# A change to a kernel

A Trainium2 kernel in Tile for eight cores. Each change is traced through the code before it is run; then its result is given, and at the end why.

## The inputs

From the reference program:

~~~python
D_MODEL = 1024
BATCH = 1
SEQ = 2048
DEPTH = 2
CTX_LEN = 256
GRID_W = 64
Q_BLOCK = 128
ROPE_THETA = 10000.0
EPS = 1e-6
MLA_HEADS = 6
MLA_Q_RANK = 256
MLA_KV_RANK = 128
MLA_NOPE = 64
MLA_ROPE = 32
MLA_V = 64
MLA_WIDTH = MLA_HEADS * MLA_V
GQA_HEADS = 6
GQA_KV_HEADS = 2
GQA_HEAD_DIM = 64
GQA_WIDTH = GQA_HEADS * GQA_HEAD_DIM
CONV_CH = 256
CONV_K = 31
MIX_WIDTH = MLA_WIDTH + GQA_WIDTH + CONV_CH
L_MLA_KV = 0
L_MLA_KR = L_MLA_KV + MLA_KV_RANK
L_GQA_K = L_MLA_KR + MLA_ROPE
L_GQA_V = L_GQA_K + GQA_KV_HEADS * GQA_HEAD_DIM
KV_COLS = L_GQA_V + GQA_KV_HEADS * GQA_HEAD_DIM
OFF_MLA_Q = 0
OFF_KV = OFF_MLA_Q + MLA_Q_RANK
OFF_GQA_Q = OFF_KV + KV_COLS
OFF_CONV = OFF_GQA_Q + GQA_WIDTH
OFF_GATE = OFF_CONV + 2 * CONV_CH
IN_COLS = OFF_GATE + MIX_WIDTH
kernel_name = "hybrid_mla_gqa_conformer_dit"
_drawn_inputs = setup_float32
def setup_float32(seed: int = 0) -> dict:
    key = jax.random.key(0)
    ks = jax.random.split(key, 24)
    f32 = jnp.float32
    nrm = lambda k, shape, s: jax.random.normal(k, shape, f32) * s
    L, D = DEPTH, D_MODEL
    return {
        'x': nrm(ks[0], (BATCH, SEQ, D), 1.0),
        'c': nrm(ks[1], (BATCH, D), 1.0),
        'ctx': nrm(ks[2], (BATCH, CTX_LEN, D), 1.0),
        'c_ctx': nrm(ks[3], (D,), 1.0),
        'norm_w': 1.0 + nrm(ks[4], (L, D), 0.05),
        'w_mod': nrm(ks[5], (L, D, 3 * D), 0.5 * D ** -0.5),
        'b_mod': nrm(ks[6], (L, 3 * D), 0.02),
        'w_in': nrm(ks[7], (L, D, IN_COLS), D ** -0.5),
        'mla_q_norm': 1.0 + nrm(ks[8], (L, MLA_Q_RANK), 0.05),
        'mla_w_uq': nrm(ks[9], (L, MLA_Q_RANK, MLA_HEADS * (MLA_NOPE + MLA_ROPE)), MLA_Q_RANK ** -0.5),
        'mla_kv_norm': 1.0 + nrm(ks[10], (L, MLA_KV_RANK), 0.05),
        'mla_w_ukv': nrm(ks[11], (L, MLA_KV_RANK, MLA_HEADS * (MLA_NOPE + MLA_V)), MLA_KV_RANK ** -0.5),
        'gqa_q_norm': 1.0 + nrm(ks[12], (L, GQA_HEAD_DIM), 0.05),
        'gqa_k_norm': 1.0 + nrm(ks[13], (L, GQA_HEAD_DIM), 0.05),
        'conv_dw_w': nrm(ks[14], (L, CONV_K, CONV_CH), CONV_K ** -0.5),
        'conv_dw_b': nrm(ks[15], (L, CONV_CH), 0.02),
        'conv_ln_w': 1.0 + nrm(ks[16], (L, CONV_CH), 0.05),
        'conv_ln_b': nrm(ks[17], (L, CONV_CH), 0.02),
        'conv_pw_w': nrm(ks[18], (L, CONV_CH, CONV_CH), CONV_CH ** -0.5),
        'conv_pw_b': nrm(ks[19], (L, CONV_CH), 0.02),
        'w_out': nrm(ks[20], (L, MIX_WIDTH, D), MIX_WIDTH ** -0.5),
        'final_norm_w': 1.0 + nrm(ks[21], (D,), 0.05),
    }
def setup_float32(seed=0):
    import zlib
    import numpy as np
    out = dict(_drawn_inputs(seed))
    spreads = {}
    factors = {'ctx': 8.0,
     'c_ctx': 7.48,
     'norm_w': 8.0,
     'b_mod': 6.087,
     'mla_q_norm': 8.0,
     'mla_w_uq': 4.122,
     'mla_kv_norm': 8.0,
     'gqa_q_norm': 8.0,
     'gqa_k_norm': 8.0,
     'conv_dw_b': 8.0,
     'conv_ln_w': 8.0,
     'conv_ln_b': 8.0,
     'conv_pw_b': 8.0}
    for name, (base, spread) in spreads.items():
        noise = np.random.default_rng([zlib.crc32(name.encode()), seed]).standard_normal(out[name].shape)
        drawn = base * np.exp(spread * noise) if base else spread * noise
        out[name] = __import__('jax').numpy.asarray(drawn.astype(out[name].dtype))
    for name, factor in factors.items():
        out[name] = (out[name] * factor).astype(out[name].dtype)
    return out
def setup_inputs():
    return {k: jnp.asarray(v).astype(jnp.bfloat16) for k, v in setup_float32(0).items()}
~~~

## The kernel

This version passes the check below. Parts that the changes do not touch are left out, as marked.

~~~python
import numpy as np
import concourse.bass as bass
from concourse import mybir
from concourse.masks import make_identity
F32, F16, BF16 = mybir.dt.float32, mybir.dt.float16, mybir.dt.bfloat16
AF, ALU, AX = mybir.ActivationFunctionType, mybir.AluOpType, mybir.AxisListType
ALL = ("core_a", "core_b", "hbm")
GROUPS = [list(range(8))]
EPS = 1e-6
KONE = 64.0
def input_shard_spec():
    return {
        "x": (None, ALL, None),
        "ctx": (None, ALL, None),
        "w_mod": (None, None, ALL),
    }
def _rope_tables():
    tab = np.zeros((8, 3, 128, 192), np.float32)
    def cs(dim, row, col):
        half = dim // 4
        fr = 10000.0 ** (-np.arange(half, dtype=np.float64) / half)
        ar, ac = row[:, None] * fr[None], col[:, None] * fr[None]
        c = np.concatenate([np.cos(ar), np.cos(ar), np.cos(ac), np.cos(ac)], 1)
        s = np.concatenate([-np.sin(ar), np.sin(ar), -np.sin(ac), np.sin(ac)], 1)
        return c, s
# ... lines 26 to 35 left out
TILES = [(0, 128), (128, 128), (256, 32)]
def kernel(tc, ins, outs):
    nc = tc.nc
    out = outs[0]
    V, S, P, T, SY = nc.vector, nc.scalar, nc.gpsimd, nc.tensor, nc.sync
    pid = nc.partition_id()
    from contextlib import ExitStack
    es = ExitStack()
    with es:
        cst = es.enter_context(tc.sbuf_pool(name="cst", bufs=1))
        wp = es.enter_context(tc.sbuf_pool(name="wp", bufs=1))
        st = es.enter_context(tc.sbuf_pool(name="st", bufs=2))
        kp = es.enter_context(tc.sbuf_pool(name="kp", bufs=2))
        dr = es.enter_context(tc.tile_pool(name="dr", bufs=1, space=bass.MemoryType.DRAM))
        pp = es.enter_context(tc.psum_pool(name="pp", bufs=2))
        cnt = [0]
        def ps_mm(dtype=F32, free=512):
            cnt[0] += 1
            return pp.tile([128, free], dtype, name=f"mm{cnt[0]}", tag="mm", bufs=3)
        def ps_st():
            cnt[0] += 1
            return pp.tile([128, 512], F32, name=f"st{cnt[0]}", tag="st", bufs=3)
        def ps_o(dtype=F32, free=512):
            cnt[0] += 1
            return pp.tile([128, free], dtype, name=f"po{cnt[0]}", tag="po", bufs=2)
        SLOT = {}
        for nm in ("xhat", "xb0", "xb1", "xb2", "gb0", "gb1", "ob"):
            SLOT[nm] = ("big4", 4096, 3)
        for nm in ("kv", "sq", "qb", "sqq", "q32", "ropeA", "ropeB", "gq", "gk", "h32", "otmp", "cx", "c32", "z", "junk", "ccv"):
            SLOT[nm] = ("mid", 2560, 8)
        for nm in ("th", "zz", "scp"):
            SLOT[nm] = ("sm", 1280, 5)
        for nm in ("h0", "h1", "KS0", "KS1", "pt", "diag"):
            SLOT[nm] = ("A", 4608, 6)
        def stage():
            cnt[0] += 1
            t = kp.tile([128, 2304], F16, name=f"stg{cnt[0]}", tag="kt", bufs=5)
            return [t[:, q * 768:(q + 1) * 768].rearrange("p (h d) -> p h d", h=6) for q in range(2)]
        SLOT["fw"] = ("big4", 4096, 3)
        def stile(shape, dtype, tag, bufs=None):
            cnt[0] += 1
            if tag in SLOT:
                slot, size, bufs = SLOT[tag]
                es_ = mybir.dt.size(dtype)
                free = int(np.prod(shape[1:]))
                t = st.tile([128, size // es_], dtype, name=f"{tag}{cnt[0]}", tag=slot, bufs=bufs)
                v = t[0:shape[0], 0:free]
                if len(shape) == 3:
                    v = v.rearrange("p (a b) -> p a b", b=shape[2])
                return v
            return st.tile(shape, dtype, name=f"{tag}{cnt[0]}", tag=tag, bufs=bufs)
        id32 = cst.tile([128, 128], F32, name="id32")
        id16 = cst.tile([128, 128], F16, name="id16")
        idb = cst.tile([128, 128], BF16, name="idb")
        make_identity(nc, id32[:])
        V.tensor_copy(id16[:], id32[:])
        V.tensor_copy(idb[:], id32[:])
        mhalf = cst.tile([128, 16], F32, name="mhalf")
        V.memset(mhalf[:], -0.5)
        vec = cst.tile([102, 128], BF16, name="vec")
        row = {}
        at = 0
        for nm, n in (("c", 8), ("c_ctx", 8), ("norm_w", 16), ("b_mod", 48), ("mla_q_norm", 4),
                      ("mla_kv_norm", 2), ("conv_dw_b", 4), ("conv_ln_w", 4), ("conv_ln_b", 4), ("conv_pw_b", 4)):
# ... lines 100 to 104 left out
        dww = cst.tile([124, 128], BF16, name="dww")
        S.dma_start(out=dww[:], in_=ins["conv_dw_w"][:, :, :].flatten().rearrange("(r p) -> r p", p=128))
        wmt = wp.tile([128, 8, 1024], BF16, name="wmt", tag="w_out", bufs=1)
# ... lines 108 to 110 left out
        x = [cst.tile([n, 1024], F32, name=f"x{i}") for i, (o, n) in enumerate(TILES)]
        xb = [stile([n, 1024], BF16, f"xb{i}", bufs=1) for i, (o, n) in enumerate(TILES)]
        SY.dma_start(out=xb[0][:], in_=ins["x"][0, 0:128, :])
        SY.dma_start(out=xb[1][:], in_=ins["x"][0, 128:256, :])
        SY.dma_start(out=xb[2][:], in_=ins["ctx"][0, :, :])
        WG = ((256, 672), (1056, 1184, 1312, 1440), (1184, 1312, 1440, 1568), (0, 256), (672, 1056),
              (1568, 1952), (1952, 2336), (2336, 2592))
        def load_weights(l):
            src = ins["w_in"][l, :, :].rearrange("(k p) n -> p k n", p=128)
            wmap = {}
            def load_in(gs):
                for gi in gs:
                    g = WG[gi]
                    w = wp.tile([128, 8, 416], BF16, name=f"w{l}_{gi}", tag="w_in", bufs=3)
                    at_ = 0
                    for a, b in zip(g[::2], g[1::2]):
                        SY.dma_start(out=w[:, :, at_:at_ + b - a], in_=src[:, :, a:b])
                        wmap[a, b] = (w, at_ - a)
                        at_ += b - a
            def get(k, a, b):
                for (x0, x1), (w, sh) in wmap.items():
                    if x0 <= a and b <= x1:
                        return w[:, k, a + sh:b + sh]
                assert 0, (a, b)
            load_in((0, 1, 2))
            uq = wp.tile([128, 2, 576], BF16, name=f"uq{l}", tag="uq", bufs=1)
            SY.dma_start(out=uq[:], in_=ins["mla_w_uq"][l, :, :].rearrange("(k p) n -> p k n", p=128))
            ukv = wp.tile([128, 768], BF16, name=f"ukv{l}", tag="ukv", bufs=1)
            SY.dma_start(out=ukv[:], in_=ins["mla_w_ukv"][l, :, :])
            load_in((3, 4, 5, 6, 7))
            pw = wp.tile([128, 2, 256], BF16, name=f"pw{l}", tag="pw", bufs=2)
            SY.dma_start(out=pw[:], in_=ins["conv_pw_w"][l, :, :].rearrange("(k p) n -> p k n", p=128))
            return get, uq, ukv, pw
        def load_wout(l):
            wo = wp.tile([128, 8, 1024], BF16, name=f"wo{l}", tag="w_out", bufs=1)
            SY.dma_start(out=wo[:], in_=ins["w_out"][l, :, :].rearrange("(k p) n -> p k n", p=128))
            return wo
        wts = load_weights(0)
        rope = cst.tile([128, 3, 192], F32, name="rope")
        rtab = nc.inline_tensor(_rope_tables(), name="rope_tab")
        P.dma_start(out=rope[:], in_=rtab[bass.ds(pid * 3, 3), :, :].rearrange("t p f -> p t f"))
        gqw = cst.tile([128, 2, 2, 64], BF16, name="gqw")
        for j, nm in enumerate(("gqa_q_norm", "gqa_k_norm")):
# ... lines 154 to 156 left out
        VT = cst.tile([128, 102], F32, name="VT")
# ... lines 158 to 160 left out
        DWT = cst.tile([128, 2, 31, 2], F32, name="DWT")
# ... lines 162 to 165 left out
        th = cst.tile([128, 16], F32, name="cth")
        S.activation(th[:], cc, AF.Tanh, scale=0.5)
        sc = cst.tile([128, 16], F32, name="csc")
        V.scalar_tensor_tensor(sc[:], th[:], 1.0, cc, op0=ALU.add, op1=ALU.mult)
        V.tensor_scalar(sc[:], sc[:], 0.5, None, op0=ALU.mult)
        s4 = cst.tile([128, 8, 4], F16, name="s4")
# ... lines 172 to 174 left out
        modS = cst.tile([128, 3, 2, 2], F32, name="modS")
        modR = cst.tile([128, 8, 12], F32, name="modR")
# ... lines 177 to 186 left out
        def allgather(dst, src, pattern):
            with tc.collective(replica_groups=GROUPS, shared_outs=[dst], sems=1) as cc_:
                (recv,) = cc_.sems
                inc = cc_.remote_dma_broadcast_einops(dst, src, remote_sem=recv, repeat=pattern)
                cc_.wait_inc(recv, inc, acquire=[dst])
        allgather(modR[:], modS[:].rearrange("p j l s -> p (j l s)"), "R p f -> S p R f")
        MB = cst.tile([128, 24, 2, 2], F32, name="MB")
# ... lines 194 to 197 left out
        G = cst.tile([128, 2, 2, 8], F32, name="G")
# ... lines 199 to 203 left out
        def gate_bcast(l, s):
            gb = stile([128, 1024], F32, f"gb{s}", bufs=1)
            for hh in range(2):
                pg = ps_mm()
                for j in range(4):
                    gc = stile([128, 128], F32, "gcol")
                    V.tensor_copy(gc[:], MB[:, 16 + hh * 4 + j, l, s:s + 1].broadcast_to([128, 128]))
                    T.matmul(pg[:, j * 128:(j + 1) * 128], gc[:], id32[:], start=True, stop=True)
                S.copy(gb[:, hh * 512:(hh + 1) * 512], pg[:])
            return gb
        def rstd_of(ss, n, w, scale):
            ms = stile([128, 8], F32, "ms")
            rs = stile([128, 8], F32, "rs", bufs=6)
            P.tensor_scalar(ms[0:n, 0:w], ss, scale, EPS, op0=ALU.mult, op1=ALU.add)
            P.tensor_tensor(rs[0:n, 0:w], ms[0:n, 0:w], mhalf[0:n, 0:w], op=ALU.pow)
            return rs[0:n, 0:w]
        negX = [cst.tile([128, 97], F16, name=f"negX{i}") for i in range(4)]
        for z in negX:
            P.memset(z[:], 0.0)
        nx = [0]
        HR = cst.tile([128, 10, 120], F16, name="HR")
        P.memset(HR[:], 0.0)
        def layer(l, wts):
            w, uq, ukv, pw = wts
            last = l == 1
            hilo = l == 0
            parts = 2 if hilo else 1
            hh = [stile([128, 8, 288], F16, f"h{i}", bufs=1) for i in range(parts)]
            xhs = []
            for i, (o, n) in enumerate(TILES):
                junk = stile([128, 1024], BF16, "junk", bufs=1)
                ss = stile([128, 1], F32, "ss", bufs=3)
                S.activation(junk[0:n, :], x[i][:], AF.Square, accum_out=ss[0:n, :])
                rs = rstd_of(ss[0:n, :], n, 1, 1.0 / 1024)
                xh = stile([128, 1024], F32, "xhat")
                V.tensor_scalar(xh[0:n, :], x[i][:], rs, None, op0=ALU.mult)
                xhs.append(xh)
            for k in range(8):
                pt = ps_mm()
                for i, (o, n) in enumerate(TILES):
                    T.transpose(pt[:, o:o + n], xhs[i][0:n, k * 128:(k + 1) * 128], id32[0:n, 0:n])
# ... lines 245 to 269 left out
            def do_rope(src, n, nh, d, ct, stb, tag):
                A = stile([128, 6, 64], F32, "ropeA")
                B = stile([128, 6, 64], F32, "ropeB")
                Av, Bv = A[0:n, 0:nh, 0:d], B[0:n, 0:nh, 0:d]
                ctb = ct.unsqueeze(1).broadcast_to([n, nh, d])
                V.tensor_tensor(Av, src, ctb, op=ALU.mult)
                f = d // 4
                sv = src.rearrange("p h (a q f) -> p h a q f", a=2, q=2)
                bv = B[0:n, 0:nh, 0:d].rearrange("p h (a q f) -> p h a q f", a=2, q=2)
                tv = stb.rearrange("p (a q f) -> p a q f", a=2, q=2)
                for q in range(2):
                    V.tensor_tensor(bv[:, :, :, q, :], sv[:, :, :, 1 - q, :],
                                    tv[:, :, q, :].unsqueeze(1).broadcast_to([n, nh, 2, f]), op=ALU.mult)
                V.tensor_tensor(Av, Av, Bv, op=ALU.add)
                return Av
            def inproj(ps, o, n, a, b, k_parts):
                for k in range(8):
                    for q in range(k_parts):
                        T.matmul(ps, hh[q][:, k, o:o + n], w(k, a, b), start=(k == 0 and q == 0),
                                 stop=(k == 7 and q == k_parts - 1))
            def normT(src, n, nk, rs, grow, gscale, res):
# ... lines 291 to 306 left out
                res.extend([chi, clo][0:parts])
                yield
            def split(dst, src, sl):
                S.copy(dst[0][sl], src)
                if hilo:
                    V.tensor_tensor(dst[1][sl], src, dst[0][sl], op=ALU.subtract)
            def heads_T(stg, dst, n, o, h0, nh, rows):
                for q in range(parts):
                    r = rows[q]
                    pt = ps_o(F16, 1024)
                    for h in range(nh):
                        T.transpose(pt[0:r, h * n:(h + 1) * n], stg[q][0:n, h, 0:r], id16[0:n, 0:n])
                    (S.copy if q == 0 else V.tensor_copy)(dst[q][0:r, h0:h0 + nh, o:o + n],
                                                          pt[0:r, 0:nh * n].rearrange("p (h n) -> p h n", h=nh))
            def interleave(gens):
                gens = list(gens)
                while gens:
                    for g in list(gens):
                        try:
                            next(g)
                        except StopIteration:
                            gens.remove(g)
            KS = [stile([97, 8, 288], F16, f"KS{i}", bufs=1) for i in range(parts)]
            VS = stile([128, 2, 8, 65], F16, "VS", bufs=1)
            VCt = stile([32, 8, 65], F16, "VCt", bufs=1)
            VCS = stile([16, 2, 8, 65], F16, "VCS", bufs=1)
            P.memset(VS[:, :, :, 64:65], 1.0)
            P.memset(VCt[:, :, 64:65], 1.0)
            def kv_chain(i):
                o, n = TILES[i]
                ps = ps_mm()
                inproj(ps[0:n, 0:416], o, n, 256, 672, parts)
                kv = stile([128, 416], F32, "kv")
                S.copy(kv[0:n, :], ps[0:n, 0:416])
                yield
                sq = stile([128, 416], F32, "sq")
                ss = stile([128, 8], F32, "kss", bufs=3)
                V.tensor_tensor(sq[0:n, 0:288], kv[0:n, 0:288], kv[0:n, 0:288], op=ALU.mult)
                V.tensor_reduce(ss[0:n, 0:1], sq[0:n, 0:128], axis=AX.X, op=ALU.add)
                V.tensor_reduce(ss[0:n, 1:3], sq[0:n, 160:288].rearrange("p (g d) -> p g d", g=2), axis=AX.X, op=ALU.add)
                V.tensor_scalar(ss[0:n, 1:3], ss[0:n, 1:3], 2.0, None, op0=ALU.mult)
                rs = rstd_of(ss[0:n, 0:3], n, 3, 1.0 / 128)
                yield
                ct = []
                yield from normT(kv[0:n, 0:128], n, 1, rs[:, 0:1], row["mla_kv_norm"] + l, 1.0, ct)
                pks = []
                for g in range(2):
                    pk = ps_mm()
                    for q in range(parts):
                        T.matmul(pk[0:n, 0:384], ct[q][:, 0, 0:n], ukv[:, g * 384:(g + 1) * 384], start=(q == 0), stop=(q == parts - 1))
                    pks.append(pk[0:n, 0:384].rearrange("p (h d) -> p h d", h=3))
                vdst = VS[:, i, :, :] if i < 2 else VCt[:]
                stg = stage()
                P.memset(stg[0][0:n, :, 96:97], KONE)
                for g in range(2):
                    split(stg, pks[g][:, :, 0:64], (slice(0, n), slice(g * 3, g * 3 + 3), slice(0, 64)))
                    S.copy(vdst[:, g * 3:g * 3 + 3, 0:64], pks[g][:, :, 64:128])
                P.tensor_copy(vdst[:, 6:8, 0:64], kv[0:n, 288:416].rearrange("p (g d) -> p g d", g=2))
                kr = do_rope(kv[0:n, 128:160].unsqueeze(1), n, 1, 32, rope[0:n, i, 0:32], rope[0:n, i, 32:64], "kr")
                split(stg, kr.broadcast_to([n, 6, 32]), (slice(0, n), slice(0, 6), slice(64, 96)))
                yield
                heads_T(stg, KS, n, o, 0, 6, (97, 96))
                yield
                stg = stage()
                P.memset(stg[0][0:n, 0:2, 64:96], 0.0)
                P.memset(stg[0][0:n, 0:2, 96:97], KONE)
                gk = stile([128, 2, 64], F32, "gk")
                V.tensor_tensor(gk[0:n], kv[0:n, 160:288].rearrange("p (g d) -> p g d", g=2),
                                rs[:, 1:3].unsqueeze(2).broadcast_to([n, 2, 64]), op=ALU.mult)
                gr = do_rope(gk[0:n], n, 2, 64, Ck[0:n, i, 0, :], Ck[0:n, i, 1, :], "gk")
                split(stg, gr, (slice(0, n), slice(0, 2), slice(0, 64)))
                yield
                heads_T(stg, KS, n, o, 6, 2, (97, 64))
            if hilo:
                P.memset(KS[1][64:97, 6:8, :], 0.0)
                P.memset(KS[1][96:97, :, :], 0.0)
            interleave(kv_chain(i) for i in range(3))
            SY.dma_start(out=VCS[:, 0, :, :], in_=VCt[0:16])
            SY.dma_start(out=VCS[:, 1, :, :], in_=VCt[16:32])
            KD = [dr.tile([97, 8, 8 * 288], F16, name=f"KD{l}_{q}") for q in range(parts)]
            VX = cst.tile([128, 8, 1040], F16, name=f"VX{l}", tag="VX")
            VC = cst.tile([128, 1040], F16, name=f"VC{l}", tag="VC")
            for q in range(parts):
                allgather(KD[q][:, :, :], KS[q][:].rearrange("p h t -> p (h t)"), "R p f -> S p R f")
            allgather(VX[:], VS[:].rearrange("p a h d -> p (a h d)"), "R p f -> S p R f")
            allgather(VC[:], VCS[:].rearrange("p a h d -> p (a h d)"), "R p f -> S (R p) f")
            ntok = 256 if last else 288
            YC = stile([128, 2, 348], F16, "YC", bufs=1)
            if not last:
                P.memset(YC[:], 0.0)
            HB = stile([128, 2, 4, 15], F16, "HB", bufs=1)
            if last:
                P.memset(HB[:], 0.0)
            def chmajor(ps, a):
                for k in range(8):
                    T.matmul(ps, w(k, a, a + 128), hh[0][:, k, 0:ntok], start=(k == 0), stop=(k == 7))
            for c in range(2):
                pa, pg = ps_st(), ps_st()
# ... lines 405 to 418 left out
            def gates(j):
                pg = ps_st()
                chmajor(pg[:, 0:ntok], 1568 + j * 128)
                th = stile([128, 288], F32, "th")
                S.activation(th[:, 0:ntok], pg[:, 0:ntok], AF.Tanh, scale=0.5)
                V.scalar_tensor_tensor(gT[:, j, 0:ntok], th[:, 0:ntok], 1.0, pg[:, 0:ntok], op0=ALU.add, op1=ALU.mult)
            QS = [stile([128, 12, 288], F16, f"QS{i}", bufs=1) for i in range(parts)]
            def q_chain(i):
                o, n = TILES[i]
                qb = stile([128, 640], F32, "qb")
                for a, b, w0 in ((0, 256, 0), (256, 640, 416)):
                    ps = ps_mm()
                    inproj(ps[0:n, 0:b - a], o, n, a + w0, b + w0, parts)
                    S.copy(qb[0:n, a:b], ps[0:n, 0:b - a])
                yield
                sq = stile([128, 640], F32, "sqq", bufs=1)
                ss = stile([128, 8], F32, "kss", bufs=3)
                V.tensor_tensor(sq[0:n, :], qb[0:n, :], qb[0:n, :], op=ALU.mult)
                V.tensor_reduce(ss[0:n, 0:1], sq[0:n, 0:256], axis=AX.X, op=ALU.add)
                V.tensor_reduce(ss[0:n, 1:7], sq[0:n, 256:640].rearrange("p (g d) -> p g d", g=6), axis=AX.X, op=ALU.add)
                V.tensor_scalar(ss[0:n, 1:7], ss[0:n, 1:7], 4.0, None, op0=ALU.mult)
                rs = rstd_of(ss[0:n, 0:7], n, 7, 1.0 / 256)
                yield
                ct = []
                yield from normT(qb[0:n, 0:256], n, 2, rs[:, 0:1], row["mla_q_norm"] + 2 * l, 96.0 ** -0.5, ct)
                q32 = stile([128, 6, 96], F32, "q32")
                for g in range(2):
                    pq = ps_mm()
                    for k in range(2):
                        for q in range(parts):
                            T.matmul(pq[0:n, 0:288], ct[q][:, k, 0:n], uq[:, k, g * 288:(g + 1) * 288],
                                     start=(k == 0 and q == 0), stop=(k == 1 and q == parts - 1))
                    S.copy(q32[0:n, g * 3:g * 3 + 3, :], pq[0:n, 0:288].rearrange("p (h d) -> p h d", h=3))
                yield
                stg = stage()
                split(stg, q32[0:n, :, 0:64], (slice(0, n), slice(0, 6), slice(0, 64)))
                qr = do_rope(q32[0:n, :, 64:96], n, 6, 32, rope[0:n, i, 0:32], rope[0:n, i, 32:64], "qr")
                split(stg, qr, (slice(0, n), slice(0, 6), slice(64, 96)))
                yield
                heads_T(stg, QS, n, o, 0, 6, (96, 96))
                yield
                stg = stage()
                P.memset(stg[parts - 1][0:n, :, 64:96], 0.0)
                gq = stile([128, 6, 64], F32, "gq")
                V.tensor_tensor(gq[0:n], qb[0:n, 256:640].rearrange("p (g d) -> p g d", g=6),
                                rs[:, 1:7].unsqueeze(2).broadcast_to([n, 6, 64]), op=ALU.mult)
                gr = do_rope(gq[0:n], n, 6, 64, Cq[0:n, i, 0, :], Cq[0:n, i, 1, :], "gq")
                split(stg, gr, (slice(0, n), slice(0, 6), slice(0, 64)))
                if hilo:
                    S.copy(stg[0][0:n, :, 64:128], gr)
                yield
                heads_T(stg, QS, n, o, 6, 6, (128, 96) if hilo else (96,))
            if hilo:
                P.memset(QS[1][96:97, 0:6, :], 0.0)
            interleave(q_chain(i) for i in range(2 if last else 3))
            for j in range(8):
                gates(j)
            wo = load_wout(l)
            nwts = None if last else load_weights(1)
            for c in range(2):
                V.tensor_copy(YC[:, c, 0:15], HR[:, bass.ds(pid, 1), c * 60 + 15:c * 60 + 30].rearrange("p a t -> p (a t)"))
                V.tensor_copy(YC[:, c, 271:286], HR[:, bass.ds(pid + 2, 1), c * 60:c * 60 + 15].rearrange("p a t -> p (a t)"))
                if not last:
                    V.tensor_copy(YC[:, c, 286:301], HR[:, bass.ds(pid, 1), c * 60 + 45:c * 60 + 60].rearrange("p a t -> p (a t)"))
                    V.tensor_copy(YC[:, c, 333:348], HR[:, bass.ds(pid + 2, 1), c * 60 + 30:c * 60 + 45].rearrange("p a t -> p (a t)"))
            wd = 256 if last else 318
            CVs = {}
            def conv_pe(c):
                pc = ps_mm()
                for t in range(31):
                    if t % 16 == 0:
                        dg = stile([128, 16, 128], BF16, "diag")
                        for u in range(t, min(31, t + 16)):
                            P.tensor_scalar(dg[:, u % 16, :], idb[:], DWT[:, l, u, c:c + 1], None, op0=ALU.mult)
                    T.matmul(pc[:, 0:wd], dg[:, t % 16, :], YC[:, c, t:t + wd], start=(t == 0), stop=(t == 30))
                CVs[c] = stile([128, 318], F32, "ccv")
                bcol = row["conv_dw_b"] + 2 * l + c
                S.activation(CVs[c][:, 0:wd], pc[:, 0:wd], AF.Identity, bias=VT[:, bcol:bcol + 1])
            yT = gT
            cT = stile([128, 2, 288], F16, "cT", bufs=1)
            def conv_ln(i):
                    o, n = TILES[i]
                    co = o if i < 2 else 286
                    pt = ps_mm()
                    for c in range(2):
                        T.transpose(pt[0:n, c * 128:(c + 1) * 128], CVs[c][:, co:co + n], id32[:])
                    stt = stile([128, 6], F32, "bns")
                    mv = stile([128, 2], F32, "bna")
                    V.bn_stats(stt[0:n], pt[0:n, 0:256])
                    V.bn_aggr(mv[0:n], stt[0:n])
                    rs = rstd_of(mv[0:n, 1:2], n, 1, 1.0)
                    z = stile([128, 256], F32, "z")
                    V.tensor_scalar(z[0:n], pt[0:n, 0:256], mv[0:n, 0:1], rs, op0=ALU.subtract, op1=ALU.mult)
                    yield
                    pt2 = ps_mm()
                    for c in range(2):
                        T.transpose(pt2[:, c * 128:c * 128 + n], z[0:n, c * 128:(c + 1) * 128], id32[0:n, 0:n])
                    for c in range(2):
                        zz = stile([128, 128], F32, "zz")
                        lw, lb = row["conv_ln_w"] + 2 * l + c, row["conv_ln_b"] + 2 * l + c
                        V.tensor_scalar(zz[:, 0:n], pt2[:, c * 128:c * 128 + n], VT[:, lw:lw + 1], VT[:, lb:lb + 1],
                                        op0=ALU.mult, op1=ALU.add)
                        th = stile([128, 288], F32, "th")
                        S.activation(th[:, 0:n], zz[:, 0:n], AF.Tanh, scale=0.5)
                        V.scalar_tensor_tensor(cT[:, c, o:o + n], th[:, 0:n], 1.0, zz[:, 0:n], op0=ALU.add, op1=ALU.mult)
            def conv_pw():
                hb = stile([128, 2], F32, "hb")
                V.tensor_scalar(hb[:], VT[:, row["conv_pw_b"] + 2 * l:row["conv_pw_b"] + 2 * l + 2], 0.5, None, op0=ALU.mult)
                for m in range(2):
                    pc = ps_mm()
                    for c in range(2):
                        T.matmul(pc[:, 0:ntok], pw[:, c, m * 128:(m + 1) * 128], cT[:, c, 0:ntok], start=(c == 0), stop=(c == 1))
                    tmp = stile([128, 288], F32, "th")
                    S.activation(tmp[:, 0:ntok], pc[:, 0:ntok], AF.Identity, bias=hb[:, m:m + 1], scale=0.25)
                    V.tensor_tensor(yT[:, 6 + m, 0:ntok], tmp[:, 0:ntok], gT[:, 6 + m, 0:ntok], op=ALU.mult)
            KT, KC = {}, {}
            def load_one(kh, q):
                cnt[0] += 1
                kt = kp.tile([128, 2304], F16, name=f"kt{cnt[0]}", tag="kt", bufs=5)[:].rearrange("p (r t) -> p r t", r=8)
                cols = slice(kh * 288, (kh + 1) * 288)
                if hilo and kh >= 6 and q == 1:
                    rows = 128
                    SY.dma_start(out=kt[0:64, :, :], in_=KD[0][0:64, :, cols])
                    SY.dma_start(out=kt[64:128, :, :], in_=KD[1][0:64, :, cols])
                else:
                    rows = 97 if q == 0 else 96
                    SY.dma_start(out=kt[0:rows], in_=KD[q][0:rows, :, cols])
                kc = kp.tile([128, 2, 8, 16], F16, name=f"kc{cnt[0]}", tag=f"kc{q}", bufs=3 - q)
                P.tensor_copy(kc[0:rows], kt[0:rows, :, 256:288].rearrange("p r (a t) -> p a r t", a=2))
                KC[kh, q] = kc
                KT.setdefault(kh, {})[q] = kt
            def load_hi(kh):
                if kh not in KT:
                    load_one(kh, 0)
            def load_lo(kh):
                if hilo and 1 not in KT[kh]:
                    load_one(kh, 1)
            O = {}
            def new_o(j):
                O[j] = [stile([n, 2, 64], F16, f"O{i}") for i, (o, n) in enumerate(TILES)]
            def finish_pair(j):
                for i, (o, n) in enumerate(TILES[0:2] if last else TILES):
                    pt = ps_mm(F16, 1024)
                    T.transpose(pt[:, 0:n], O[j][i][:].rearrange("p h d -> p (h d)"), id16[0:n, 0:n])
                    V.tensor_tensor(yT[:, j, o:o + n], pt[:, 0:n], gT[:, j, o:o + n], op=ALU.mult)
            def kvh(h):
                return h if h < 6 else 6 + (h - 6) // 3
            def neg_dve(mx, n):
                z = negX[nx[0] % 4]
                nx[0] += 1
                m1 = stile([128, 1], F32, "m1", bufs=4)
                V.tensor_reduce(m1[0:n], mx, axis=AX.X, op=ALU.max, negate=True)
                V.tensor_scalar(z[0:n, 96:97], m1[0:n], 1.0 / KONE, None, op0=ALU.mult)
                return z
            def neg_pe(h, z, n, o):
                pr = ps_mm()
                T.matmul(pr[0:97, 0:n], z[0:n, :], id16[0:n, 0:n], start=True, stop=True)
                V.tensor_copy(QS[1 if hilo and h >= 6 else 0][96:97, h, o:o + n], pr[96:97, 0:n])
            MX, NZ = {}, {}
            def s_part(h, j):
                kt = KT[kvh(h)][0]
                kr_ = 96 if h < 6 else 64
                if j == 10:
                    ps = ps_mm()
                    T.matmul(ps[0:32, 0:256], QS[0][0:kr_, h, 256:288], kt[0:kr_, :, 256:288], start=True, stop=True)
                    NZ[h, 2] = neg_dve(ps[0:32, 0:256], 32)
                    return
                t, p = j // 5, j % 5
                if p == 0:
                    MX[t] = stile([128, 5], F32, "mx", bufs=4)
                mx = MX[t]
                q = QS[0][0:kr_, h, t * 128:(t + 1) * 128]
                ps = ps_mm()
                w_ = 512 if p < 4 else 256
                if p < 4:
                    T.matmul(ps[:, :], q, kt[0:kr_, 2 * p:2 * p + 2, 0:256], start=True, stop=True)
                else:
                    T.matmul(ps[:, 0:256], q, kt[0:kr_, :, 256:288], start=True, stop=True)
                if (last and p in (1, 3)) or (h >= 6 and p == 1):
                    sc = stile([128, 512], BF16, "scp")
                    sj = stile([128, 512], BF16, "scp")
                    S.copy(sc[:], ps[:, :])
                    V.tensor_scalar(sj[:], sc[:], 1.0, -3.0e38, op0=ALU.mult, op1=ALU.max, accum_out=mx[:, p:p + 1])
                else:
                    V.tensor_reduce(mx[:, p:p + 1], ps[:, 0:w_], axis=AX.X, op=ALU.max)
                if p == 4:
                    NZ[h, t] = neg_dve(mx[:], 128)
            def kchunk(kh, a_, rows, c):
                kt = KT[kh][a_]
                if c < 16:
                    return kt[0:rows, c // 2, (c % 2) * 128:(c % 2) * 128 + 128]
                a = c - 16
                return KC[kh, a_][0:rows, a, :, :].rearrange("p r t -> p (r t)")
            def vchunk(c, kh):
                if c < 16:
                    b = (c % 2) * 520 + kh * 65
                    return VX[:, c // 2, b:b + 65]
                b = (c - 16) * 520 + kh * 65
                return VC[:, b:b + 65]
            def st_mm(ps, kt, c, h, o, n):
                prods = [(0, 0, 97)]
                if hilo:
                    prods = [(0, 1, 96), (1, 0, 96), (0, 0, 97)] if h < 6 else [(1, 0, 128), (0, 1, 97)]
                for i, (a, b, rows) in enumerate(prods):
                    T.matmul(ps, kchunk(kvh(h), a, rows, c), QS[b][0:rows, h, o:o + n], start=(i == 0), stop=(i == len(prods) - 1))
            queue = []
            def pump(keep):
                while len(queue) > keep:
                    queue.pop(0)()
            def pv_group(h, g, pts, po):
                for c in (2 * g, 2 * g + 1):
                    for t in range(2):
                        T.matmul(po[:, t * 65:(t + 1) * 65], pts[c // 8][:, c % 8, t * 128:(t + 1) * 128],
                                 vchunk(c, kvh(h)), start=(c == 0 and t == 0), stop=(c == 17 and t == 1),
                                 skip_group_check=True)
            def pv_end(h, po, ptc):
                if ptc is not None:
                    for a in range(2):
                        T.matmul(po[0:32, 130:195], ptc[:, a * 32:(a + 1) * 32], vchunk(16 + a, kvh(h)),
                                 start=(a == 0), stop=(a == 1), skip_group_check=True)
                rz = stile([128, 4], F32, "rz")
                V.reciprocal(rz[:, 0:2], po[:, 0:130].rearrange("p (t d) -> p t d", t=2)[:, :, 64])
                for t in range(2):
                    V.tensor_scalar(O[h // 2][t][:, h % 2, :], po[:, t * 65:t * 65 + 64], rz[:, t:t + 1], 0.5, op0=ALU.mult, op1=ALU.mult)
                if ptc is not None:
                    V.reciprocal(rz[0:32, 2:3], po[0:32, 194:195])
                    V.tensor_scalar(O[h // 2][2][:, h % 2, :], po[0:32, 130:194], rz[0:32, 2:3], 0.5, op0=ALU.mult, op1=ALU.mult)
            def slot(idx, order, extra):
                h = order[idx]
                if idx + 1 < len(order):
                    for t in range(2 if last else 3):
                        o, n = TILES[t]
                        neg_pe(order[idx + 1], NZ[order[idx + 1], t], n, o)
                if idx + 3 < len(order):
                    load_hi(kvh(order[idx + 3]))
                if idx + 2 < len(order):
                    load_lo(kvh(order[idx + 2]))
                if h % 2 == 0:
                    new_o(h // 2)
                sp = list(range(10 if last else 11)) if idx + 2 < len(order) else []
                pts, po, ptc = [], ps_o(), None
                kt = KT[kvh(h)]
                for g in range(9):
                    ps = ps_st()
                    for c in range(2):
                        st_mm(ps[:, c * 256:(c + 1) * 256], kt, 2 * g + c, h, 0, 256)
                    if g % 4 == 0:
                        pt = stile([128, 8, 256], BF16, "pt")
                        pts.append(pt)
                    a = (2 * g) % 8
                    S.activation(pt[:, a:a + 2, :].rearrange("p a b -> p (a b)"), ps[:, :], AF.Exp)
                    queue.append(lambda g=g: pv_group(h, g, pts, po))
                    for _ in range(2 if len(sp) > 9 - g else 1):
                        if sp:
                            s_part(order[idx + 2], sp.pop(0))
                    if g == 4 and not last:
                        ps = ps_mm()
                        for a in range(2):
                            st_mm(ps[:, a * 32:(a + 1) * 32], kt, 16 + a, h, 256, 32)
                        ptc = stile([128, 64], BF16, "ptc")
                        S.activation(ptc[:], ps[:, 0:64], AF.Exp)
                    pump(3)
                    if extra:
                        extra.pop(0)()
                queue.append(lambda: pv_end(h, po, ptc))
                if h % 2 == 1:
                    queue.append(lambda: None)
                    queue.append(lambda: finish_pair(h // 2))
            order = list(range(12))
            with tc.manual_schedule(engines={mybir.EngineType.PE}):
                for a in range(3):
                    load_hi(kvh(order[a]))
                    if a < 2:
                        load_lo(kvh(order[a]))
                for a in range(2):
                    for j in range(10 if last else 11):
                        s_part(order[a], j)
                    if a == 0:
                        for t in range(2 if last else 3):
                            o, n = TILES[t]
                            neg_pe(order[0], NZ[order[0], t], n, o)
                for idx in range(12):
                    extra = []
                    if idx in (2, 3):
                        extra = [lambda: conv_pe(idx - 2)]
                    elif idx == 4:
                        gens = [conv_ln(i) for i in range(2 if last else 3)]
                        for _ in range(2):
                            for ge in gens:
                                extra.append(lambda ge=ge: next(ge, None))
                    elif idx == 5:
                        extra = [lambda: None, conv_pw]
                    slot(idx, order, extra)
                pump(0)
            for i, (o, n) in enumerate(TILES[0:2] if last else TILES):
                if i != 1:
                    gb = gate_bcast(l, 0 if i < 2 else 1)
                for a in (0, 512):
                    ps = ps_mm()
                    for k in range(8):
                        T.matmul(ps[0:n, :], yT[:, k, o:o + n], wo[:, k, a:a + 512], start=(k == 0), stop=(k == 7))
                    tmp = stile([128, 512], F32, "otmp")
                    V.tensor_tensor(tmp[0:n], ps[0:n, :], gb[0:n, a:a + 512], op=ALU.mult)
                    P.tensor_tensor(x[i][:, a:a + 512], x[i][:, a:a + 512], tmp[0:n], op=ALU.add)
            return nwts
# ... lines 724 to 726 left out
        P.dma_start(out=fw[:], in_=ins["final_norm_w"][:].partition_broadcast(128))
# ... lines 728 to 734 left out
        od = dr.tile([8, 128, 2048], BF16, name="od")
# ... lines 736 to 740 left out
~~~

## The check

Each version is built for the chip and then run in the instruction-level simulator with its race detector on. The run must end, and the outputs must be finite and agree with the reference within bounds. A version can fail by a data race, a semaphore race, a deadlock, NaN or inf, wrong values, a read of memory that it has not written, or a refusal by the build. The simulator fills memory that was never written with NaN and refuses most reads of bytes that still belong to an earlier tile. Tile gives a tile its slot at its first write; tiles of one tag take their slots in the order in which the code first writes them, while other ready work may be reordered; a deadlock over slots is found when the kernel is built.

## Change 1, to the kernel above

~~~diff
--- before.py
+++ after.py
@@ -45,7 +45,7 @@
         cst = es.enter_context(tc.sbuf_pool(name="cst", bufs=1))
         wp = es.enter_context(tc.sbuf_pool(name="wp", bufs=1))
         st = es.enter_context(tc.sbuf_pool(name="st", bufs=2))
-        kp = es.enter_context(tc.sbuf_pool(name="kp", bufs=2))
+        kp = es.enter_context(tc.sbuf_pool(name="kp", bufs=1))
         dr = es.enter_context(tc.tile_pool(name="dr", bufs=1, space=bass.MemoryType.DRAM))
         pp = es.enter_context(tc.psum_pool(name="pp", bufs=2))
         cnt = [0]
@@ -65,12 +65,12 @@
             SLOT[nm] = ("mid", 2560, 8)
         for nm in ("th", "zz", "scp"):
             SLOT[nm] = ("sm", 1280, 5)
-        for nm in ("h0", "h1", "KS0", "KS1", "pt", "diag"):
+        for nm in ("h0", "h1", "KS0", "KS1", "pt"):
             SLOT[nm] = ("A", 4608, 6)
         def stage():
-            cnt[0] += 1
-            t = kp.tile([128, 2304], F16, name=f"stg{cnt[0]}", tag="kt", bufs=5)
+            t = stile([128, 2048], F16, "stg")
             return [t[:, q * 768:(q + 1) * 768].rearrange("p (h d) -> p h d", h=6) for q in range(2)]
+        SLOT["stg"] = SLOT["diag"] = ("big4", 4096, 3)
         SLOT["fw"] = ("big4", 4096, 3)
         def stile(shape, dtype, tag, bufs=None):
             cnt[0] += 1
@@ -217,6 +217,10 @@
             P.tensor_scalar(ms[0:n, 0:w], ss, scale, EPS, op0=ALU.mult, op1=ALU.add)
             P.tensor_tensor(rs[0:n, 0:w], ms[0:n, 0:w], mhalf[0:n, 0:w], op=ALU.pow)
             return rs[0:n, 0:w]
+        KB = [kp.tile([128, 8, 288], F16, name=f"kb{i}") for i in range(5)]
+        for i, kb in enumerate(KB):
+            P.memset(kb[96:128, :, :], KONE if i < 3 else 0.0)
+        kbn = [0, 0]
         negX = [cst.tile([128, 97], F16, name=f"negX{i}") for i in range(4)]
         for z in negX:
             P.memset(z[:], 0.0)
@@ -326,7 +330,7 @@
                             next(g)
                         except StopIteration:
                             gens.remove(g)
-            KS = [stile([97, 8, 288], F16, f"KS{i}", bufs=1) for i in range(parts)]
+            KS = [stile([96, 8, 288], F16, f"KS{i}", bufs=1) for i in range(parts)]
             VS = stile([128, 2, 8, 65], F16, "VS", bufs=1)
             VCt = stile([32, 8, 65], F16, "VCt", bufs=1)
             VCS = stile([16, 2, 8, 65], F16, "VCS", bufs=1)
@@ -357,7 +361,6 @@
                     pks.append(pk[0:n, 0:384].rearrange("p (h d) -> p h d", h=3))
                 vdst = VS[:, i, :, :] if i < 2 else VCt[:]
                 stg = stage()
-                P.memset(stg[0][0:n, :, 96:97], KONE)
                 for g in range(2):
                     split(stg, pks[g][:, :, 0:64], (slice(0, n), slice(g * 3, g * 3 + 3), slice(0, 64)))
                     S.copy(vdst[:, g * 3:g * 3 + 3, 0:64], pks[g][:, :, 64:128])
@@ -365,25 +368,22 @@
                 kr = do_rope(kv[0:n, 128:160].unsqueeze(1), n, 1, 32, rope[0:n, i, 0:32], rope[0:n, i, 32:64], "kr")
                 split(stg, kr.broadcast_to([n, 6, 32]), (slice(0, n), slice(0, 6), slice(64, 96)))
                 yield
-                heads_T(stg, KS, n, o, 0, 6, (97, 96))
+                heads_T(stg, KS, n, o, 0, 6, (96, 96))
                 yield
                 stg = stage()
-                P.memset(stg[0][0:n, 0:2, 64:96], 0.0)
-                P.memset(stg[0][0:n, 0:2, 96:97], KONE)
+                for q in range(parts):
+                    P.memset(stg[q][0:n, 0:2, 64:96], 0.0)
                 gk = stile([128, 2, 64], F32, "gk")
                 V.tensor_tensor(gk[0:n], kv[0:n, 160:288].rearrange("p (g d) -> p g d", g=2),
                                 rs[:, 1:3].unsqueeze(2).broadcast_to([n, 2, 64]), op=ALU.mult)
                 gr = do_rope(gk[0:n], n, 2, 64, Ck[0:n, i, 0, :], Ck[0:n, i, 1, :], "gk")
                 split(stg, gr, (slice(0, n), slice(0, 2), slice(0, 64)))
                 yield
-                heads_T(stg, KS, n, o, 6, 2, (97, 64))
-            if hilo:
-                P.memset(KS[1][64:97, 6:8, :], 0.0)
-                P.memset(KS[1][96:97, :, :], 0.0)
+                heads_T(stg, KS, n, o, 6, 2, (96, 96))
             interleave(kv_chain(i) for i in range(3))
             SY.dma_start(out=VCS[:, 0, :, :], in_=VCt[0:16])
             SY.dma_start(out=VCS[:, 1, :, :], in_=VCt[16:32])
-            KD = [dr.tile([97, 8, 8 * 288], F16, name=f"KD{l}_{q}") for q in range(parts)]
+            KD = [dr.tile([96, 8, 8 * 288], F16, name=f"KD{l}_{q}") for q in range(parts)]
             VX = cst.tile([128, 8, 1040], F16, name=f"VX{l}", tag="VX")
             VC = cst.tile([128, 1040], F16, name=f"VC{l}", tag="VC")
             for q in range(parts):
@@ -468,8 +468,9 @@
                     S.copy(stg[0][0:n, :, 64:128], gr)
                 yield
                 heads_T(stg, QS, n, o, 6, 6, (128, 96) if hilo else (96,))
+            P.memset(QS[0][96:128, 0:6 if hilo else 12, :], 0.0)
             if hilo:
-                P.memset(QS[1][96:97, 0:6, :], 0.0)
+                P.memset(QS[1][96:128, :, :], 0.0)
             interleave(q_chain(i) for i in range(2 if last else 3))
             for j in range(8):
                 gates(j)
@@ -485,12 +486,19 @@
             CVs = {}
             def conv_pe(c):
                 pc = ps_mm()
+                dg = {}
+                def diags(u):
+                    dg[u] = stile([128, 16, 128], BF16, "diag")
+                    for t in range(u * 16, min(31, u * 16 + 16)):
+                        V.tensor_scalar(dg[u][:, t % 16, :], idb[:], DWT[:, l, t, c:c + 1], None, op0=ALU.mult)
+                diags(0)
+                yield
+                diags(1)
+                yield
                 for t in range(31):
-                    if t % 16 == 0:
-                        dg = stile([128, 16, 128], BF16, "diag")
-                        for u in range(t, min(31, t + 16)):
-                            P.tensor_scalar(dg[:, u % 16, :], idb[:], DWT[:, l, u, c:c + 1], None, op0=ALU.mult)
-                    T.matmul(pc[:, 0:wd], dg[:, t % 16, :], YC[:, c, t:t + wd], start=(t == 0), stop=(t == 30))
+                    T.matmul(pc[:, 0:wd], dg[t // 16][:, t % 16, :], YC[:, c, t:t + wd], start=(t == 0), stop=(t == 30))
+                    if t % 5 == 4 and t < 30:
+                        yield
                 CVs[c] = stile([128, 318], F32, "ccv")
                 bcol = row["conv_dw_b"] + 2 * l + c
                 S.activation(CVs[c][:, 0:wd], pc[:, 0:wd], AF.Identity, bias=VT[:, bcol:bcol + 1])
@@ -534,17 +542,16 @@
             KT, KC = {}, {}
             def load_one(kh, q):
                 cnt[0] += 1
-                kt = kp.tile([128, 2304], F16, name=f"kt{cnt[0]}", tag="kt", bufs=5)[:].rearrange("p (r t) -> p r t", r=8)
+                kt = KB[kbn[q] % (3 - q) + 3 * q]
+                kbn[q] += 1
                 cols = slice(kh * 288, (kh + 1) * 288)
                 if hilo and kh >= 6 and q == 1:
-                    rows = 128
                     SY.dma_start(out=kt[0:64, :, :], in_=KD[0][0:64, :, cols])
                     SY.dma_start(out=kt[64:128, :, :], in_=KD[1][0:64, :, cols])
                 else:
-                    rows = 97 if q == 0 else 96
-                    SY.dma_start(out=kt[0:rows], in_=KD[q][0:rows, :, cols])
+                    SY.dma_start(out=kt[0:96, :, :], in_=KD[q][:, :, cols])
                 kc = kp.tile([128, 2, 8, 16], F16, name=f"kc{cnt[0]}", tag=f"kc{q}", bufs=3 - q)
-                P.tensor_copy(kc[0:rows], kt[0:rows, :, 256:288].rearrange("p r (a t) -> p a r t", a=2))
+                P.tensor_copy(kc[:], kt[:, :, 256:288].rearrange("p r (a t) -> p a r t", a=2))
                 KC[kh, q] = kc
                 KT.setdefault(kh, {})[q] = kt
             def load_hi(kh):
@@ -576,24 +583,23 @@
                 V.tensor_copy(QS[1 if hilo and h >= 6 else 0][96:97, h, o:o + n], pr[96:97, 0:n])
             MX, NZ = {}, {}
             def s_part(h, j):
-                kt = KT[kvh(h)][0]
-                kr_ = 96 if h < 6 else 64
+                kt = KT[kvh(h)][1 if hilo and h >= 6 else 0]
                 if j == 10:
                     ps = ps_mm()
-                    T.matmul(ps[0:32, 0:256], QS[0][0:kr_, h, 256:288], kt[0:kr_, :, 256:288], start=True, stop=True)
+                    T.matmul(ps[0:32, 0:256], QS[0][0:128, h, 256:288], kt[0:128, :, 256:288], start=True, stop=True)
                     NZ[h, 2] = neg_dve(ps[0:32, 0:256], 32)
                     return
                 t, p = j // 5, j % 5
                 if p == 0:
                     MX[t] = stile([128, 5], F32, "mx", bufs=4)
                 mx = MX[t]
-                q = QS[0][0:kr_, h, t * 128:(t + 1) * 128]
+                q = QS[0][0:128, h, t * 128:(t + 1) * 128]
                 ps = ps_mm()
                 w_ = 512 if p < 4 else 256
                 if p < 4:
-                    T.matmul(ps[:, :], q, kt[0:kr_, 2 * p:2 * p + 2, 0:256], start=True, stop=True)
+                    T.matmul(ps[:, :], q, kt[0:128, 2 * p:2 * p + 2, 0:256], start=True, stop=True)
                 else:
-                    T.matmul(ps[:, 0:256], q, kt[0:kr_, :, 256:288], start=True, stop=True)
+                    T.matmul(ps[:, 0:256], q, kt[0:128, :, 256:288], start=True, stop=True)
                 if (last and p in (1, 3)) or (h >= 6 and p == 1):
                     sc = stile([128, 512], BF16, "scp")
                     sj = stile([128, 512], BF16, "scp")
@@ -616,11 +622,11 @@
                 b = (c - 16) * 520 + kh * 65
                 return VC[:, b:b + 65]
             def st_mm(ps, kt, c, h, o, n):
-                prods = [(0, 0, 97)]
+                prods = [(0, 0)]
                 if hilo:
-                    prods = [(0, 1, 96), (1, 0, 96), (0, 0, 97)] if h < 6 else [(1, 0, 128), (0, 1, 97)]
-                for i, (a, b, rows) in enumerate(prods):
-                    T.matmul(ps, kchunk(kvh(h), a, rows, c), QS[b][0:rows, h, o:o + n], start=(i == 0), stop=(i == len(prods) - 1))
+                    prods = [(0, 1), (1, 0), (0, 0)] if h < 6 else [(1, 0), (0, 1)]
+                for i, (a, b) in enumerate(prods):
+                    T.matmul(ps, kchunk(kvh(h), a, 128, c), QS[b][:, h, o:o + n], start=(i == 0), stop=(i == len(prods) - 1))
             queue = []
             def pump(keep):
                 while len(queue) > keep:
@@ -700,7 +706,8 @@
                 for idx in range(12):
                     extra = []
                     if idx in (2, 3):
-                        extra = [lambda: conv_pe(idx - 2)]
+                        ge = conv_pe(idx - 2)
+                        extra = [lambda: next(ge, None)] * 8 + [lambda: list(ge)]
                     elif idx == 4:
                         gens = [conv_ln(i) for i in range(2 if last else 3)]
                         for _ in range(2):
~~~

### Trace

1. Hunks, in order.
- `kp` default goes to `bufs=1`; the `kc` tiles still give their own count.
- `diag` leaves tag "A" (6 slots) for "big4" (4096 B, 3 slots). `stage()` leaves the `kt` ring for "big4".
- Five persistent tiles `KB`, rows 96:128 preset to 64 (three) or 0 (two), and counters `kbn`.
- `KS` and `KD` shrink from 97 to 96 rows; the KONE column of the staging goes; columns 64:96 of both staging parts are zeroed for GQA keys.
- `QS` rows 96:128 are zeroed.
- `conv_pe` becomes a generator, its diagonals built on V.
- `load_one` takes `KB` entries round robin instead of new `kt` tiles.
- `s_part` and `st_mm` contract over 128 rows; `s_part` for h >= 6 in layer 0 reads part 1.
- The driver spreads `conv_pe` over the nine groups.

2. Space. `kt` was 5 x 4608 B; `KB` is 5 x [8 x 288] F16 = 5 x 4608 B. "big4" stays 3 x 4096 B, and "A" stays six slots. `kc` keeps 3 and 2 buffers. No growth. The list form with `name=` and no tag in a one-buffer pool is that of `negX`, where each name is a separate tile.

3. Staging in "big4". A tile holds 2048 F16 elements and 2 x 768 are used. Can three slots lock up? `interleave` has chains 0, 1 and 2 each write a first staging tile, then each runs `heads_T`, then each asks for a second. The second tile of chain 0 waits for transposes that come earlier in the code. Every release lies before the request, so no cycle appears. The xhat tiles end with their transposes, before any staging.

4. Bytes of the staging. Keys, MLA: columns 0:64 by `split(stg, pks[g]...)`, 64:96 by the rope `split`, and `heads_T(..., (96, 96))` reads 0:96. Keys, GQA: 0:64 by `split`, 64:96 by `P.memset(stg[q][0:n, 0:2, 64:96], 0.0)` for both parts. Queries, GQA, layer 0: part 0 has 0:128 and part 1 has 0:96. Layer 1: `stg[parts - 1]` is part 0, and its 64:96 is zeroed. All read columns are written, so no NaN comes from here.

5. Does the 128-row contraction add anything unwanted? For h < 6 in layer 0, QS[0] rows 96:128 are zero except row 96 after `neg_pe`, and `KB` 0..2 hold 64 there: the product is the negated maximum once. QS[1] rows are 0; the lo buffers hold 0. For h >= 6, (1, 0) pairs [K hi; K lo] with two copies of q hi, and (0, 1) pairs K hi, zeros and 64 with q lo, zeros and the negated row. `s_part(h)` runs before `neg_pe(h)`, so row 96 is still 0 for h < 6 and in layer 1. The lo buffers take 64:128 only from kh 6 and 7, which come last; layer 1 loads no lo part. The algebra closes provided each buffer holds the head it is meant to hold.

6. `conv_pe`. Yields: two after the diagonals, then at t = 4, 9, 14, 19, 24, 29, eight in all. `extra` is eight `next` calls and one `list(ge)`, and a slot pops nine times, so t = 30 and `CVs[c]` are done within the slot. `ge` is rebound only after slots 2 and 3 end. `pc` keeps one of three `mm` banks from g = 2 to 8; `s_part`, the g == 4 block and `finish_pair` each need one at a time and free it, and slots come from a free pool. Two diag tiles are live; for c = 1 the second waits on matmuls already issued. No cycle.

7. The key ring. `kt = KB[kbn[q] % (3 - q) + 3 * q]` picks a fixed tile, so a reused buffer is not a new tile: an access sees the last write in code order. Which buffers are still needed when a load is traced? Before the slots, `load_hi` for heads 0, 1, 2 takes KB0, KB1, KB2, and `load_lo` for 0, 1 takes KB3, KB4.
In `slot(0)` the order is: `neg_pe`, `load_hi(kvh(order[idx + 3]))`, `load_lo(kvh(order[idx + 2]))`, then `kt = KT[kvh(h)]` and the loop over g with `st_mm`.
`load_hi(3)`: kbn[0] = 3, 3 % 3 = 0, KB0. `load_lo(2)`: kbn[1] = 2, 2 % 2 + 3 = 3, KB3. Both hold head 0, and head 0's eighteen chunks have yet to be multiplied.

8. Is there anything that saves the old bytes? `KT[0][0]` is the same object KB0, and `kchunk` reads `kt[0:rows, c // 2, ...]` for c < 16. Tile orders by traced access: the DMA waits for `s_part(0)`, and the later `st_mm` waits for the DMA. So head 0 is multiplied with rows of head 3 (hi) and head 2 (lo). Only `KC[0, ...]`, chunks 16 and 17, keeps head 0, as `kc` are real pooled tiles. The old `kt` tiles had the sixth load wait for the release of head 0's tile; that protection has gone. Middle trip, slot 2: `load_hi(5)` goes to KB2, head 2's own. For the GQA heads reloads are rare, as `load_hi` skips a kh already in `KT`, yet slots 0 to 4 at least are hit. Everything is ordered, so this is not a race.

9. Wrong finite values or overflow? The negated maximum in QS row 96 came from `s_part(0)` with the true keys of head 0. The exponential then takes scores against head 3's keys minus that maximum, with no clamp. The size of the scores: q elements are about 8 x 4.122 = 33 (mla_q_norm, mla_w_uq), k elements about 8 (mla_kv_norm), 96 terms, scale `96.0 ** -0.5`: the spread is about 33 x 8 = 264. The maximum over some 2300 keys varies between independent key sets by a scale of about 264 / 3.9, near 68. A difference above 88, where exp leaves fp32 and bf16 range, should occur for about a fifth of the queries. normT is partly left out, but its arguments carry the weight row and scale used here.

10. What follows an inf: `pt` holds inf, the PV matmul gives inf in the sum column and inf or NaN in the values, `V.reciprocal` gives 0, and inf x 0 in `V.tensor_scalar` is NaN. It enters O, `yT`, x and, through the keys, every later result.

11. Remaining: `P.memset(QS[1][96:128, :, :], 0.0)` precedes the chains, which write rows 0:96 of part 1, so it is not lost. `P.tensor_copy(kc[:], ...)` reads 128 rows, of which 96:128 are preset (for the lo part of kh 6 and 7 in layer 0 they are loaded too) and the rest loaded by DMA.

12. Weighing. No build refusal, cycle or unwritten read was found. The certain fault on every schedule is the early overwrite of KB0 and KB3 in the first slot. With score spreads in the hundreds and a maximum belonging to other keys, the exponential is expected to overflow, so NaN or inf should be met before a comparison of finite values; finite wrong values are the alternative.

Verdict before the run: it produces NaN or inf (chance of passing: 3 in 100).

### Result

The version produced NaN or inf.

~~~text
concourse.bass_interp.WorkerFailure: Worker process crashed during simulation: 2 (exit code 1), 3 (exit code 1), 4 (exit code 1), 5 (exit code 1), 6 (exit code 1), 7 (exit code 1), 8 (exit code 1)
Worker 2 raised bass_rust.NonfiniteError: dt.float32@st288_1495_set:[[512, 128], [1, 512]]_acted has 1 nonfinite elements, 0.00152587890625%
(The other workers' errors are in this exception's `raised`, and on stderr.)
~~~

## Trying a fix

Steps 7 and 8 found it: st288_1495_set, with 1 nonfinite element after Exp, likely scores overwritten keys. Loads must follow the slot's last st_mm. s_part(6) in slot 4 then cannot await part 1 in KB3, still head 4's; it must read part 0's 96 rows.

~~~diff
--- before.py
+++ after.py
@@ -584,8 +584,9 @@
             MX, NZ = {}, {}
             def s_part(h, j):
-                kt = KT[kvh(h)][1 if hilo and h >= 6 else 0]
+                kt = KT[kvh(h)][0]
+                kr_ = 96 if hilo and h >= 6 else 128
                 if j == 10:
                     ps = ps_mm()
-                    T.matmul(ps[0:32, 0:256], QS[0][0:128, h, 256:288], kt[0:128, :, 256:288], start=True, stop=True)
+                    T.matmul(ps[0:32, 0:256], QS[0][0:kr_, h, 256:288], kt[0:kr_, :, 256:288], start=True, stop=True)
                     NZ[h, 2] = neg_dve(ps[0:32, 0:256], 32)
                     return
@@ -594,11 +595,11 @@
                     MX[t] = stile([128, 5], F32, "mx", bufs=4)
                 mx = MX[t]
-                q = QS[0][0:128, h, t * 128:(t + 1) * 128]
+                q = QS[0][0:kr_, h, t * 128:(t + 1) * 128]
                 ps = ps_mm()
                 w_ = 512 if p < 4 else 256
                 if p < 4:
-                    T.matmul(ps[:, :], q, kt[0:128, 2 * p:2 * p + 2, 0:256], start=True, stop=True)
+                    T.matmul(ps[:, :], q, kt[0:kr_, 2 * p:2 * p + 2, 0:256], start=True, stop=True)
                 else:
-                    T.matmul(ps[:, 0:256], q, kt[0:128, :, 256:288], start=True, stop=True)
+                    T.matmul(ps[:, 0:256], q, kt[0:kr_, :, 256:288], start=True, stop=True)
                 if (last and p in (1, 3)) or (h >= 6 and p == 1):
                     sc = stile([128, 512], BF16, "scp")
@@ -656,8 +657,4 @@
                         o, n = TILES[t]
                         neg_pe(order[idx + 1], NZ[order[idx + 1], t], n, o)
-                if idx + 3 < len(order):
-                    load_hi(kvh(order[idx + 3]))
-                if idx + 2 < len(order):
-                    load_lo(kvh(order[idx + 2]))
                 if h % 2 == 0:
                     new_o(h // 2)
@@ -687,4 +684,8 @@
                     if extra:
                         extra.pop(0)()
+                if idx + 3 < len(order):
+                    load_hi(kvh(order[idx + 3]))
+                if idx + 2 < len(order):
+                    load_lo(kvh(order[idx + 2]))
                 queue.append(lambda: pv_end(h, po, ptc))
                 if h % 2 == 1:
~~~

Three hi and two lo buffers now suffice: each reload follows the last multiplication of its old head, and s_part(idx + 2) finds part 0 loaded one slot earlier. For layer 0's GQA heads, 96 rows add only zeros beyond row 64 and leave out the preset 64. No tile is added, so space and slot counts stand. A second fault behind the first, perhaps in the spread convolution, is the remaining risk; a pass is likely. Chance of passing: 86 in 100.

The patched version passed the check.

The run confirms that loading after the slot's products, with `s_part` on part 0, removes the nonfinite result; the patched version was not run on a chip. The patch cures the fault. Given up: the place of both loads before the slot's products, and the 128-row contraction in `s_part` for layer 0's GQA heads. The moved loads and the row count were not tested alone. The try's "Loads must follow the slot's last st_mm" is stricter than needed: the slot's last `st_mm` products to read `KB` are those of g = 7, since chunks 16 and 17 are read from `KC`.

## Why change 1 failed

Deciding rule, from the code: a fixed tile holds its last write in program order, so a reader placed after a reload is ordered behind it and gets the new head's keys. Before the change each load made a new `kt` tile, and a tile's slot passed on only after its last reader.

On a chip the harm is real too: the printed order multiplies head 0 by other heads' keys. Not run.

The trace in hindsight. Steps 7 and 8 decided it, and their counts hold: `kbn[0]` is 3 and `kbn[1]` is 2 at the first slot; in layer 0 the overwritten slots are 0 to 4.

Step 9 is false where it says "independent key sets": rows 64:96 come from `kr.broadcast_to([n, 6, 32])`, the same for all six MLA heads, so 32 of 96 terms agree and "about a fifth" has no basis. Its "k elements about 8 (mla_kv_norm), 96 terms" names the wrong source for the same 32 terms: `kr` is made from `kv[0:n, 128:160]`, which passes neither `rs` nor the `mla_kv_norm` row, so the spread of 264 is not established either. Step 9 also rests on `normT`, partly left out, as it says. The message settles the choice that step 12 left open between overflow and finite wrong values. The trace named no second fault, and the patched version showed none.

To carry over. When a ring of pooled tiles becomes a fixed list picked by a counter, list for each load which entry it overwrites and check that every reader of the old contents comes earlier in program order.
